# A change to a kernel

A Trainium2 kernel in Tile for eight cores. Each change is traced through the code before it is run; then its result is given, and at the end why.

## The inputs

From the reference program:

~~~python
D_MODEL = 1024
BATCH = 1
SEQ = 2048
DEPTH = 2
CTX_LEN = 256
GRID_W = 64
Q_BLOCK = 128
ROPE_THETA = 10000.0
EPS = 1e-6
A_HEAD_DIM = 128
A_HEADS = D_MODEL // (2 * A_HEAD_DIM)
A_KV_HEADS = A_HEADS // 2
A_WIDTH = A_HEADS * A_HEAD_DIM
A_KV_WIDTH = A_KV_HEADS * A_HEAD_DIM
B_HEAD_DIM = 64
B_HEADS = D_MODEL // (4 * B_HEAD_DIM)
B_QK_WIDTH = B_HEADS * 2 * B_HEAD_DIM
B_WIDTH = B_HEADS * 2 * B_HEAD_DIM
ATTN_WIDTH = A_WIDTH + B_WIDTH
KV_COLS = 2 * A_KV_WIDTH + B_QK_WIDTH + B_WIDTH
ATTN_IN_COLS = KV_COLS + A_WIDTH + B_QK_WIDTH + ATTN_WIDTH
F_GROUPS = 4
F_WIDTH = D_MODEL
F_GROUP_DIM = F_WIDTH // F_GROUPS
N_ATTN_LAYERS = (DEPTH + 1) // 2
N_FOURIER_LAYERS = DEPTH // 2
kernel_name = "hybrid_gqa_diffattn_fourier_dit"
_drawn_inputs = setup_float32
def setup_float32(seed: int = 0) -> dict:
    key = jax.random.key(0)
    ks = jax.random.split(key, 24)
    nrm = lambda k, shape: jax.random.normal(k, shape, dtype=jnp.float32)
    D = D_MODEL
    return {
        "x": nrm(ks[0], (BATCH, SEQ, D)),
        "c": nrm(ks[1], (BATCH, D)),
        "ctx": nrm(ks[2], (BATCH, CTX_LEN, D)),
        "c_ctx": nrm(ks[3], (D,)),
        "ada_w": nrm(ks[4], (DEPTH, D, 3 * D)) * (0.5 * D ** -0.5),
        "ada_b": nrm(ks[5], (DEPTH, 3 * D)) * 0.01,
        "norm_g": 1.0 + 0.02 * nrm(ks[6], (DEPTH, D)),
        "attn_in_w": nrm(ks[7], (N_ATTN_LAYERS, D, ATTN_IN_COLS)) * D ** -0.5,
        "attn_qn_g": 1.0 + 0.02 * nrm(ks[8], (N_ATTN_LAYERS, A_HEAD_DIM)),
        "attn_kn_g": 1.0 + 0.02 * nrm(ks[9], (N_ATTN_LAYERS, A_HEAD_DIM)),
        "lam_q1": 0.1 * nrm(ks[10], (N_ATTN_LAYERS, B_HEAD_DIM)),
        "lam_k1": 0.1 * nrm(ks[11], (N_ATTN_LAYERS, B_HEAD_DIM)),
        "lam_q2": 0.1 * nrm(ks[12], (N_ATTN_LAYERS, B_HEAD_DIM)),
        "lam_k2": 0.1 * nrm(ks[13], (N_ATTN_LAYERS, B_HEAD_DIM)),
        "attn_subln_g": 1.0 + 0.02 * nrm(ks[14], (N_ATTN_LAYERS, 2 * B_HEAD_DIM)),
        "attn_out_w": nrm(ks[15], (N_ATTN_LAYERS, ATTN_WIDTH, D)) * ATTN_WIDTH ** -0.5,
        "fourier_in_w": nrm(ks[16], (N_FOURIER_LAYERS, D, 2 * F_WIDTH)) * D ** -0.5,
        "fourier_out_w": nrm(ks[17], (N_FOURIER_LAYERS, F_WIDTH, D)) * F_WIDTH ** -0.5,
        "final_g": 1.0 + 0.02 * nrm(ks[18], (D,)),
    }
def setup_float32(seed=0):
    import zlib
    import numpy as np
    out = dict(_drawn_inputs(seed))
    spreads = {}
    factors = {'ctx': 4.33,
     'c_ctx': 2.81,
     'ada_b': 6.892,
     'norm_g': 8.0,
     'attn_qn_g': 8.0,
     'attn_kn_g': 8.0,
     'lam_q1': 64.0,
     'lam_k1': 4.906,
     'lam_q2': 64.0,
     'lam_k2': 43.656,
     'attn_subln_g': 31.72,
     'final_g': 8.408}
    for name, (base, spread) in spreads.items():
        noise = np.random.default_rng([zlib.crc32(name.encode()), seed]).standard_normal(out[name].shape)
        drawn = base * np.exp(spread * noise) if base else spread * noise
        out[name] = __import__('jax').numpy.asarray(drawn.astype(out[name].dtype))
    for name, factor in factors.items():
        out[name] = (out[name] * factor).astype(out[name].dtype)
    return out
def setup_inputs():
    return {k: jnp.asarray(v).astype(jnp.bfloat16) for k, v in setup_float32(0).items()}
~~~

## The kernel

This version passes the check below. Parts that the changes do not touch are left out, as marked.

~~~python
import ml_dtypes
import numpy as np
import concourse.bass as bass
import concourse.tile as tile
from concourse import mybir
from concourse.libnrt import get_dma_mask_from_physical, logical_to_physical_core_id
F32 = mybir.dt.float32
BF = mybir.dt.bfloat16
F16 = mybir.dt.float16
AF = mybir.ActivationFunctionType
OP = mybir.AluOpType
AX = mybir.AxisListType
ET = mybir.EngineType
N_CORES = 8
GROUPS = [list(range(8))]
D = 1024
SEQ = 2048
TOK = 256
EPS = 1e-6
ALL = ("core_a", "core_b", "hbm")
def input_shard_spec():
    return {
        "x": (None, ALL, None),
        "ctx": (None, ALL, None),
        "ada_w": (None, None, ALL),
        "ada_b": (None, ALL),
    }
def _rope_tables(dim):
    rows = np.repeat(np.arange(SEQ // 64, dtype=np.float32), 64)
    cols = np.tile(np.arange(64, dtype=np.float32), SEQ // 64)
    quarter = dim // 4
    inv = (10000.0 ** (-np.arange(quarter, dtype=np.float32) / quarter)).astype(np.float32)
    ang = np.stack([rows[:, None] * inv, cols[:, None] * inv], axis=1)
    c, s = np.cos(ang), np.sin(ang)
    C = np.stack([c, c], axis=2).reshape(SEQ, dim)
    S = np.stack([-s, s], axis=2).reshape(SEQ, dim)
    return C.astype(np.float32), S.astype(np.float32)
def _phys(logical):
    return int(logical_to_physical_core_id(logical, node_id_4=0, trn_type="TRN2"))
def _bf(a):
    return np.ascontiguousarray(a).astype(ml_dtypes.bfloat16)
def kernel(tc, ins, outs):
# ... lines 43 to 55 left out
    for r in range(4):
        th = 2 * np.pi * (np.outer(n_, 4 * kp + r) % 2048) / 2048
        tabs.append(np.stack([np.cos(th), -np.sin(th)], axis=1))
    dftn_t = nc.inline_tensor(_bf(np.stack(tabs, axis=1)), name="dftn_tab")
    eye_t = nc.inline_tensor(_bf(np.eye(128)), name="eye_tab")
# ... lines 61 to 65 left out
    with contextlib.ExitStack() as es:
        pers = es.enter_context(tc.sbuf_pool(name="pers", bufs=1))
        work = es.enter_context(tc.sbuf_pool(name="work", bufs=2))
        dram = es.enter_context(tc.tile_pool(name="dramp", bufs=1, space=bass.MemoryType.DRAM))
        def T(shape, dt, name, pool=pers):
            return pool.tile(shape, dt, name=name)
# ... lines 72 to 82 left out
        ctx_sb = work.tile([32, D], BF, name="ctx_sb", bufs=1)
# ... lines 84 to 91 left out
        def load_ada(l):
            ada_w[l] = wpool.tile([128, 8, 384], BF, name="ada_w", tag="ada_w")
            nc.sync.dma_start(out=ada_w[l][:], in_=ins["ada_w"][l].rearrange("(k p) c -> p k c", p=128))
# ... lines 95 to 103 left out
        def wblock(parts, w=None, k0=0, k1=8):
            if w is None:
                w = wpool.tile([128, 8, 512], BF, name="wblk", tag="wblk", bufs=5)
            o = 0
            for c0, n in parts:
                nc.sync.dma_start(
                    out=w[:, k0:k1, o : o + n],
                    in_=w_in[0, k0 * 128 : k1 * 128, c0 : c0 + n].rearrange("(k p) c -> p k c", p=128))
                o += n
            return w
        kvpool_cm = tc.sbuf_pool(name="kv", bufs=1, side="right")
        kvpool = kvpool_cm.__enter__()
        kT_all = kvpool.tile([128, 8, 6, 288], F16, name="kT_all")
        v_all = kvpool.tile([128, 8, 2, 6, 130], BF, name="v_all")
        vc_all = kvpool.tile([128, 2, 6, 130], BF, name="vc_all")
        kT_mine = wpool.tile([128, 6, 288], F16, name="kT_mine")
        v_mine = wpool.tile([128, 2, 6, 130], BF, name="v_mine")
        kcT = kvpool.tile([128, 6, 256], F16, name="kcT")
        vc_mine = wpool.tile([32, 6, 130], BF, name="vc_mine")
        vcD = dram.tile([256, 780], BF, name="vcD")
        qT = kvpool.tile([128, 8, 256], F16, name="qT")
# ... lines 125 to 129 left out
        def allgather(dst, src, pattern, stream):
            with tc.collective(replica_groups=GROUPS, shared_outs=[dst], sems=1, stream=stream) as cc:
                (s,) = cc.sems
                inc = cc.remote_dma_broadcast_einops(dst, src, remote_sem=s, repeat=pattern)
                cc.wait_inc(s, inc, acquire=[dst])
            return cc.last_trigger.ins
        def after_send(trigger):
            with tc.issue_after(trigger):
                return nc.gpsimd.memset(mark[:], 0.0).ins
        @contextlib.contextmanager
        def after(ins):
            traced = nc.cur_bb.bb.instructions
            n = len(traced)
            yield
            for i in traced[n:]:
                if "DMA" in type(i).__name__ and not "Remote" in type(i).__name__:
                    tc.add_manual_dep(
                        i, ins.name,
                        mybir.DependencyInfo(mybir.DependencyClass.Sync, mybir.DependencyReason.DATA))
        def alltoall(dst, src, stream):
            with tc.collective(replica_groups=GROUPS, shared_outs=[dst], sems=1, stream=stream) as cc:
                (s,) = cc.sems
                inc = cc.remote_dma_broadcast_einops(dst, src, remote_sem=s, rearrange="R p S f -> S p R f")
                cc.wait_inc(s, inc, acquire=[dst])
        def rstd_of(dst, ssq, p, n, scale):
            nc.gpsimd.tensor_scalar(dst, ssq, scale, EPS, op0=OP.mult, op1=OP.add)
            nc.gpsimd.tensor_tensor(dst, dst, mhalf[:p, :n], op=OP.pow)
        psS_cm = tc.psum_pool(name="psS", bufs=2)
        psS = psS_cm.__enter__()
        psA_cm = tc.psum_pool(name="psA", bufs=2)
        psA = psA_cm.__enter__()
        def big():
            return psA.tile([128, 512], F32, name="big", tag="big", bufs=4)
        def tp(dt=F16):
            return psA.tile([128, 8, 128], dt, name="tp", tag="tp", bufs=2)
        sc_t = T([128, 8, 2], F32, "sc_t")
        silc = T([128, 8, 2], F16, "silc")
        def silu_c():
            ps = psS.tile([128, 38], BF, name="rt", tag="S")
            nc.tensor.transpose(ps[:], rows[:], identb[0:38, 0:38])
            nc.vector.tensor_copy(cvt[:], ps[:])
            nc.scalar.activation(sc_t[:], cvec, AF.Tanh, scale=0.5)
            nc.vector.scalar_tensor_tensor(sc_t[:], sc_t[:], 1.0, cvec, op0=OP.add, op1=OP.mult)
            nc.vector.tensor_scalar(silc[:], sc_t[:], 0.5, None, op0=OP.mult)
        gateD = [dram.tile([1, D], F32, name=f"gateD{l}") for l in range(2)]
        modsC = [T([128, 8, 6], F32, f"modsC{l}") for l in range(2)]
        mods_mine = [T([128, 6], F32, f"mods_mine{l}") for l in range(2)]
        modv = [m[:].rearrange("p r (j s) -> p (r j) s", s=2) for m in modsC]
        def ada(l):
            ps = big()
            for j in range(3):
                for k in range(8):
                    nc.tensor.matmul(
                        ps[:, 2 * j : 2 * j + 2], ada_w[l][:, k, j * 128 : (j + 1) * 128], silc[:, k, :],
                        start=k == 0, stop=k == 7)
            nc.vector.tensor_tensor(
                mods_mine[l][:].rearrange("p (j s) -> p j s", s=2), ps[:, 0:6].rearrange("p (j s) -> p j s", s=2),
                ada_b[:, l, :].unsqueeze(2).to_broadcast([128, 3, 2]), op=OP.add)
            return allgather(modsC[l][:].rearrange("p r f -> p (r f)"), mods_mine[l][:], "R p f -> S p (R f)", f"ada{l}")
        hT = wpool.tile([128, 8, 288], F16, name="hT")
        ssx = T([128, 3], F32, "ssx")
        rsx = T([128, 3], F32, "rsx")
        xn = wpool.tile([128, 3, D], F16, name="xn", tag="xn")
        nc.vector.memset(hT[:, 0:2, :], 0.0)
        warm = psS.tile([128, 512], F32, name="warm", tag="S")
        def warm_up(n):
            for i in range(n):
                nc.tensor.matmul(
                    warm[:], hT[:, 0, 0:128], hT[:, 0:2, 0:256], start=True, stop=True)
        tabq = T([128, 2, 2, 128], F32, "tabq", wpool)
        tabk = T([128, 2, 2, 128], F32, "tabk", wpool)
        tabqb = T([128, 2, 2, 64], F32, "tabqb", wpool)
        tabkb = rope[:, :, 256:384].rearrange("p t (a b) -> p t a b", a=2)
        w_A = wblock([(0, 256)])
        rope_tabs = []
        with tc.manual_schedule(engines={ET.PE, ET.Activation, ET.DVE}):
            warm_up(10)
            silu_c()
            warm_up(3)
            sent = ada(0)
            warm_up(8)
        with after(after_send(sent)):
            w_kB = wblock([(512, 512)])
            nc.sync.dma_start(out=rope[:], in_=rope_t[bass.ds(pid * 256, 256), :].rearrange("(t p) c -> p t c", p=128))
            nc.sync.dma_start(out=gqk[:, 0], in_=ins["attn_qn_g"][0, :].partition_broadcast(128))
            nc.sync.dma_start(out=gqk[:, 1], in_=ins["attn_kn_g"][0, :].partition_broadcast(128))
            nc.sync.dma_start(out=w_A[:, :, 256:512], in_=w_in[0, :, 256:512].rearrange("(k p) c -> p k c", p=128))
            w_vB = wblock([(1024, 512)])
            subg = T([128, 128], BF, "subg")
            nc.sync.dma_start(out=subg[:], in_=ins["attn_subln_g"][0, :].partition_broadcast(128))
            lamv = T([128, 4, 64], BF, "lamv")
            for i, nm in enumerate(["lam_q1", "lam_k1", "lam_q2", "lam_k2"]):
                nc.sync.dma_start(out=lamv[:, i], in_=ins[nm][0, :].partition_broadcast(128))
            w_qB = wblock([(2048, 512)])
            w_qA = wblock([(1536, 512)])
        with tc.manual_schedule(engines={ET.PE, ET.Activation, ET.DVE}):
            for t in range(3):
                src, p = (x_sb[:, t], 128) if t < 2 else (ctx_sb[:], 32)
                junk = work.tile([128, D], BF, name="junkb", bufs=1)
                nc.scalar.activation(
                    junk[:p], src, AF.Square, scale=D ** -0.5, accum_out=ssx[:p, t : t + 1])
                rstd_of(rsx[:p, t : t + 1], ssx[:p, t : t + 1], p, 1, 1.0)
                nc.vector.tensor_scalar(xn[:p, t], src, rsx[:p, t : t + 1], None, op0=OP.mult)
            xT = [tp() for i in range(2)]
            for t in range(2):
                for k in range(8):
                    nc.tensor.transpose(
                        xT[k // 4].rearrange("p a b -> p (a b)")[:, (k % 4) * 256 + t * 128 : (k % 4) * 256 + (t + 1) * 128],
                        xn[:, t, k * 128 : (k + 1) * 128], ident16[:])
            cT = psS.tile([128, 8, 32], F16, name="cT", tag="S")
            for k in range(8):
                nc.tensor.transpose(cT[:, k], xn[:32, 2, k * 128 : (k + 1) * 128], ident16[:32, :32])
            def mod_cols(l):
                sc = T([128, 8, 2], F32, f"sc{l}")
                nc.vector.scalar_tensor_tensor(
                    sc[:], modv[l][:, 8:16], 1.0, ngc[:, l, :].unsqueeze(2).to_broadcast([128, 8, 2]),
                    op0=OP.add, op1=OP.mult)
                return modv[l][:, 0:8], sc
            sh0, sc0 = mod_cols(0)
            for k in (0, 4, 1, 5, 2, 6, 3, 7):
                src = xT[k // 4].rearrange("p a b -> p (a b)")[:, (k % 4) * 256 : (k % 4 + 1) * 256]
                a, b = sc0[:, k, 0:1], sh0[:, k, 0:1]
                if k < 4:
                    nc.vector.tensor_scalar(hT[:, k, 0:256], src, a, b, op0=OP.mult, op1=OP.add)
                else:
                    nc.scalar.activation(hT[:, k, 0:256], src, AF.Identity, bias=b, scale=a)
            mc = wpool.tile([128, 8, 32], F32, name="mc")
            nc.vector.tensor_tensor(mc[:], cT[:], sc0[:, :, 1:2].to_broadcast([128, 8, 32]), op=OP.mult)
            nc.vector.tensor_tensor(hT[:, :, 256:288], mc[:], sh0[:, :, 1:2].to_broadcast([128, 8, 32]), op=OP.add)
            def rope_tables():
                for tab, gi, sc in ((tabk, 1, 1.0), (tabq, 0, 128.0 ** -0.5)):
                    for t in range(2):
                        nc.vector.scalar_tensor_tensor(
                            tab[:, t, 0], rope[:, t, 0:128], sc, gqk[:, gi], op0=OP.mult, op1=OP.mult
                        )
                        o4 = tab[:, t, 1].rearrange("p (a h q) -> p a h q", a=2, h=2)
                        r4 = rope[:, t, 128:256].rearrange("p (a h q) -> p a h q", a=2, h=2)
                        g4 = gqk[:, gi].rearrange("p (a h q) -> p a h q", a=2, h=2)
                        for h in range(2):
                            nc.vector.scalar_tensor_tensor(
                                o4[:, :, h], r4[:, :, h], sc, g4[:, :, 1 - h], op0=OP.mult, op1=OP.mult
                            )
                for t in range(2):
                    nc.vector.tensor_scalar(
                        tabqb[:, t], rope[:, t, 256:384].rearrange("p (a b) -> p a b", a=2), 0.125, None, op0=OP.mult
                    )
            rope_tables()
        def proj(w, c0, n, t):
            p = 128 if t < 2 else 32
            ps = big()
            for k in range(8):
                nc.tensor.matmul(
                    ps[:p, 0:n], hT[:, k, t * 128 : t * 128 + p], w[:, k, c0 : c0 + n], start=k == 0, stop=k == 7)
            return ps
        NB = 4
        scr = wpool.tile([128, 3, 4, 128], F32, name="scr", tag="xn")
        def new_r16():
            return wpool.tile([128, 8, 128], F16, name="r16", tag="r16", bufs=5)
        def heads(ps, p, n):
            return ps[:p, 0 : n * 128].rearrange("p (h d) -> p h d", d=128)
        def part_B(r16, ps, p, t, tabB):
            pv = heads(ps, p, NB)
            t1 = scr[:, 0]
            t2 = scr[:, 1]
            nc.vector.tensor_tensor(
                t1.rearrange("p h (s d) -> p (h s) d", d=64),
                pv.rearrange("p h (s d) -> p (h s) d", d=64),
                tabB[:, t, 0].unsqueeze(1).to_broadcast([128, 2 * NB, 64]),
                op=OP.mult,
            )
            kb = pv.rearrange("p h (s a f q) -> p (h s) a f q", s=2, f=2, q=16)
            ob = t2.rearrange("p h (s a f q) -> p (h s) a f q", s=2, f=2, q=16)
            sb5 = tabB[:, t, 1].rearrange("p (a f q) -> p a f q", f=2, q=16)
            for f in range(2):
                nc.vector.tensor_tensor(
                    ob[:, :, :, f], kb[:, :, :, 1 - f],
                    sb5[:, :, f].unsqueeze(1).to_broadcast([128, 2 * NB, 2, 16]), op=OP.mult)
            nc.vector.tensor_tensor(r16[:, :NB], t1, t2, op=OP.add)
        def part_A(r16, ps, p, nA, t, tabA):
            pv = heads(ps, p, nA)
            kn = wpool.tile([128, 4, 128], F32, name="kn", tag="kn", bufs=2)
            ss = work.tile([128, 4], F32, name="ss")
            rs = work.tile([128, 4], F32, name="rs")
            junk = work.tile([128, 128], F32, name="junk2")
            for h in range(nA):
                nc.scalar.activation(junk[:p], pv[:, h], AF.Square, accum_out=ss[:p, h : h + 1])
            rstd_of(rs[:p, :nA], ss[:p, :nA], p, nA, 1.0 / 128)
            return lambda: part_A2(r16, pv, kn, rs, p, nA, t, tabA)
        def part_A2(r16, pv, kn, rs, p, nA, t, tabA):
            n = NB + nA
# ... lines 320 to 327 left out
            t2 = wpool.tile([128, 4, 128], F32, name="t2a", tag="t2a")
# ... lines 329 to 334 left out
            for f in range(2):
                nc.gpsimd.tensor_tensor(
                    o5[:, :, :, f], k5[:, :, :, 1 - f],
                    s5[:, :, f].unsqueeze(1).to_broadcast([128, nA, 2, 32]), op=OP.mult)
            nc.gpsimd.tensor_tensor(r16[:, NB:n], t1[:, :nA], t2[:, :nA], op=OP.add)
        def transpose_heads(r16, p, h0, h1, dst):
            ps = tp(F16)
            for h in range(h0, h1):
                nc.tensor.transpose(ps[:, h, :p], r16[:p, h], ident16[:p, :p])
            nc.scalar.copy(dst[:, h0:h1], ps[:, h0:h1, :p])
        with tc.manual_schedule(engines={ET.PE, ET.Activation, ET.DVE}):
            kr = [new_r16() for t in range(3)]
            P3 = (128, 128, 32)
            def kA_mm(t):
                return part_A(kr[t], proj(w_A, 0, 256, t), 128, 2, t, tabk)
            def kB_mm(t):
                part_B(kr[t], proj(w_kB, 0, 512, t), 128, t, tabkb)
            def k_T(t, h0, h1):
                transpose_heads(kr[t], P3[t], h0, h1, kT_mine[:, :, t * 128 : t * 128 + P3[t]])
            def v_mm(t):
                dst = v_mine[:, t]
                ps = proj(w_vB, 0, 512, t)
                nc.scalar.copy(dst[:, 0:4, 0:128], heads(ps, P3[t], 4))
                ps = proj(w_A, 256, 256, t)
                nc.vector.tensor_copy(dst[:, 4:6, 0:128], heads(ps, P3[t], 2))
            def ctx_mm():
                cols = [(w_A, 0, 256), (w_kB, 0, 512), (w_A, 256, 256), (w_vB, 0, 512)]
                ps = [big(), big()] + [psS.tile([128, 512], F32, name="cv", tag="S") for i in range(2)]
                for k in range(8):
                    for j, (w, c0, n) in enumerate(cols):
                        nc.tensor.matmul(
                            ps[j][32 * j : 32 * j + 32, 0:n], hT[:, k, 256:288], w[:, k, c0 : c0 + n],
                            start=k == 0, stop=k == 7)
                nc.vector.tensor_copy(kr[2][:32, 0:4], ps[1][32:64, 0:512].rearrange("p (h d) -> p h d", d=128))
                nc.scalar.copy(vc_mine[:, 0:4, 0:128], ps[3][96:128, 0:512].rearrange("p (h d) -> p h d", d=128))
                nc.scalar.copy(vc_mine[:, 4:6, 0:128], ps[2][64:96, 0:256].rearrange("p (h d) -> p h d", d=128))
                return part_A(kr[2], ps[0], 32, 2, 2, None)
            def mm8(ps, w, t, k0=0, k1=8):
                for k in range(k0, k1):
                    nc.tensor.matmul(
                        ps[:], hT[:, k, t * 128 : (t + 1) * 128], w[:, k, :], start=k == 0, stop=k == 7)
            qr = [new_r16() for t in range(2)]
            def qB_mm(t):
                ps = psS.tile([128, 512], F32, name="qB", tag="S")
                mm8(ps, w_qB, t)
                part_B(qr[t], ps, 128, t, tabqb)
            rot0 = kA_mm(0)
            rot1 = kA_mm(1)
            kB_mm(0)
            rot0()
            kB_mm(1)
            rot1()
            k_T(0, 0, 4)
            rot2 = ctx_mm()
            rot2()
            k_T(1, 0, 4)
            k_T(0, 4, 6)
            v_mm(0)
            k_T(2, 0, 6)
            k_T(1, 4, 6)
            v_mm(1)
            qB_mm(0)
            qB_mm(1)
        sent = allgather(kT_all[:].rearrange("p r h t -> p r (h t)"), kT_mine[:].rearrange("p h t -> p (h t)"),
                         "R p f -> S p R f", "k")
        w_g = [None, None]
        with after(after_send(sent)):
            w_g[0] = wblock([(2560, 512)])
        nc.vector.tensor_copy(kcT[:].rearrange("p h (r t) -> p h r t", r=8),
                              kT_all[:, :, :, 256:288].rearrange("p r h t -> p h r t"))
        sent = allgather(v_all[:].rearrange("p r t h d -> p r (t h d)"), v_mine[:].rearrange("p t h d -> p (t h d)"),
                         "R p f -> S p R f", "v")
        fing = T([128, D], BF, "fing")
        last_load = after_send(sent)
        with after(last_load):
            w_g[1] = wblock([(3072, 512)])
            load_ada(1)
            nc.sync.dma_start(out=fing[:], in_=ins["final_g"][:].partition_broadcast(128))
        allgather(vcD[:], vc_mine[:].rearrange("p h d -> p (h d)"), "R p f -> S (R p) f", "vc")
        sublnf = T([128, 128], F32, "sublnf")
        nc.vector.tensor_scalar(sublnf[:], subg[:], 0.5 * (1.0 - 0.2), None, op0=OP.mult)
        gB = [(False, h, (h, h)) for h in range(4)]
        gA = [(True, 4 + j, (4 + 2 * j, 5 + 2 * j)) for j in range(2)]
        groups = [gB[0], gA[0], gB[1], gA[1], gB[2], gB[3]]
        def q_op(g, u, cols):
            isA, kv, qh = g
            if isA:
                return qT[:, qh[u], cols]
            return qT[64 * u : 64 * u + 64, qh[u], cols]
        def k_rows(g, u):
            return slice(0, 128) if g[0] else slice(64 * u, 64 * u + 64)
        mx_of, mrow_of = {}, {}
        def s_chunk(gi, t, ch, between=None):
            g = groups[gi]
            n = 512 if ch < 4 else 256
            if (gi, t) not in mx_of:
                mx_of[gi, t] = work.tile([128, 2, 5], F32, name="mx", bufs=6)
            pss = [psS.tile([128, 512], F32, name="S", tag="S") for u in range(2)]
            for u in range(2):
                r = k_rows(g, u)
                lhs = q_op(g, u, slice(t * 128, (t + 1) * 128))
                if ch < 4:
                    rhs = kT_all[r, 2 * ch : 2 * ch + 2, g[1], 0:256]
                else:
                    rhs = kcT[r, g[1], :]
                nc.tensor.matmul(pss[u][:, :n], lhs, rhs, start=True, stop=True)
            for u in range(2):
                nc.vector.tensor_reduce(mx_of[gi, t][:, u, ch : ch + 1], pss[u][:, :n], axis=AX.X, op=OP.max)
                if between:
                    between()
        mm_of = {}
        def m_max(gi, t):
            mm_of[gi, t] = work.tile([128, 2], BF, name="mm", bufs=4)
            nc.vector.tensor_reduce(mm_of[gi, t][:], mx_of[gi, t][:], axis=AX.X, op=OP.max)
        def m_rows(gi, t):
            ps = psS.tile([128, 2, 128], F32, name="mps", tag="S")
            for u in range(2):
                nc.tensor.matmul(
                    ps[:, u], mm_of[gi, t][:, u : u + 1].to_broadcast([128, 128]), identb[:], start=True, stop=True)
            if gi not in mrow_of:
                mrow_of[gi] = work.tile([128, 512], BF, name="mrow", bufs=3)
            nc.vector.tensor_scalar(
                mrow_of[gi][:].rearrange("p (u t c) -> p u t c", u=2, t=2)[:, :, t], ps[:], -1.0, None, op0=OP.mult)
        LEAD = 18
        chunks = [(g, t, ch) for g in range(6) for t in range(2) for ch in range(5)]
        with after(last_load):
            nc.sync.dma_start(out=vc_all[:].rearrange("p t h d -> p t (h d)"),
                              in_=vcD[:].rearrange("(t p) f -> p t f", p=128))
        with tc.manual_schedule(engines={ET.PE, ET.Activation, ET.DVE}):
            qps = [None, None]
            gps = [None, None]
            qa2 = [None, None]
            def q_A(t, k0, k1):
                if k0 == 0:
                    qps[t] = big()
                mm8(qps[t], w_qA, t, k0, k1)
                if k1 == 8:
                    qa2[t] = part_A(qr[t], qps[t], 128, 4, t, tabq)
            def q_T(t, h0):
                transpose_heads(qr[t], 128, h0, h0 + 4, qT[:, :, t * 128 : (t + 1) * 128])
            def gate(t, half, k0, k1):
                cs = slice(512 * half, 512 * half + 512)
                if k0 == 0:
                    gps[t] = big()
                ps = gps[t]
                mm8(ps, w_g[half], t, k0, k1)
                if k1 == 8:
                    th = work.tile([128, 512], F32, name="junk")
                    nc.scalar.activation(th[:], ps[:], AF.Tanh, scale=0.5)
                    nc.scalar.copy(gs[:, t, cs], ps[:])
                    nc.gpsimd.tensor_tensor(th[:], th[:], gs[:, t, cs], op=OP.mult)
                    nc.gpsimd.tensor_tensor(gs[:, t, cs], gs[:, t, cs], th[:], op=OP.add)
                if half == 1 and k1 == 8:
                    gB_ = gs[:, t, 512:1024].rearrange("p (h d) -> p h d", d=128)
                    nc.gpsimd.tensor_tensor(
                        gB_, gB_, sublnf[:].unsqueeze(1).to_broadcast([128, 4, 128]), op=OP.mult)
            q_T(0, 0)
            fill = [lambda k=k: q_A(0, k, k + 2) for k in (0, 2, 4, 6)]
            fill += [lambda k=k: q_A(1, k, k + 2) for k in (0, 2, 4, 6)]
            fill[4] = lambda: (q_T(1, 0), q_A(1, 0, 2))
            fill[5] = lambda: (qa2[0](), q_A(1, 2, 4))
            for h in range(2):
                fill += [lambda t=t, h=h, k=k: gate(t, h, k, k + 2) for t in range(2) for k in (0, 2, 4, 6)]
            fill.insert(13, lambda: qa2[1]())
            fill.insert(19, lambda: q_T(0, 4))
            fill.insert(26, lambda: q_T(1, 4))
            def between():
                if fill:
                    fill.pop(0)()
            for c in chunks[:LEAD]:
                s_chunk(*c, between=between)
                if c[2] == 4:
                    m_max(c[0], c[1])
                    m_rows(c[0], c[1])
            while fill:
                between()
            ada(1)
        lam2 = T([128, 2], F32, "lam2")
        lamj = T([128, 64], F32, "lamj")
        neglam = T([128, 1], F32, "neglam")
        for i in range(2):
            nc.vector.tensor_tensor_reduce(
                lamj[:], lamv[:, 2 * i], lamv[:, 2 * i + 1], 1.0, 0.0, OP.mult, OP.add, lam2[:, i : i + 1]
            )
        nc.scalar.activation(lam2[:], lam2[:], AF.Exp)
        nc.vector.scalar_tensor_tensor(neglam[:], lam2[:, 1:2], -0.2, lam2[:, 0:1], op0=OP.add, op1=OP.subtract)
        psA_cm.__exit__(None, None, None)
        wpool_cm.__exit__(None, None, None)
        w2_cm = tc.sbuf_pool(name="w2", bufs=1, reuse_waits="tile")
        w2 = w2_cm.__enter__()
        psB_cm = tc.psum_pool(name="psB", bufs=1, reuse_waits="tile")
        psB = psB_cm.__enter__()
        def k_tile(g, u, pr, i):
            r = k_rows(g, u)
            if pr < 8:
                return kT_all[r, pr, g[1], i * 128 : (i + 1) * 128]
            return kcT[r, g[1], i * 128 : (i + 1) * 128]
        def v_tile(g, pr, i):
            if pr < 8:
                return v_all[:, pr, i, g[1], 0:129]
            return vc_all[:, i, g[1], 0:129]
        st_of = {}
        def sel_round(gi, pr):
            g = groups[gi]
            mr = mrow_of[gi]
            ps = [psB.tile([128, 512], F32, name=f"ST{b}", tag=f"ST{b}", bufs=2) for b in range(2)]
            st_of[gi, pr] = ps
            for b in range(2):
                r = slice(64 * b, 64 * b + 64)
                rhs = mr[r, :] if g[0] else mr[r, b * 256 : (b + 1) * 256].unsqueeze(1).to_broadcast([64, 2, 256])
                nc.tensor.matmul(ps[b][:], selB[r], rhs, start=True, stop=False)
        def st_round(gi, pr):
            g = groups[gi]
            ps = st_of.pop((gi, pr))
            if g[0]:
                for i in range(2):
                    nc.tensor.matmul(
                        ps[i][:], k_tile(g, 0, pr, i), qT[:, g[2][0] : g[2][0] + 2, :].rearrange("p h t -> p (h t)"),
                        start=False, stop=True)
            else:
                for i in range(2):
                    for u in range(2):
                        nc.tensor.matmul(
                            ps[u][:, i * 256 : (i + 1) * 256], k_tile(g, u, pr, i), q_op(g, u, slice(0, 256)),
                            start=False, stop=i == 1)
            pt = [work.tile([128, 512], BF, name=f"PT{b}", bufs=4) for b in range(2)]
            for b in range(2):
                nc.scalar.activation(pt[b][:], ps[b][:], AF.Exp)
            return pt
        def pv_round(gi, pr, pt, U):
            g = groups[gi]
            for a in range(2):
                for b in range(2):
                    i, u = (a, b) if g[0] else (b, a)
                    for t in range(2):
                        nc.tensor.matmul(
                            U[u][:, t * 129 : (t + 1) * 129],
                            pt[a][:, b * 256 + t * 128 : b * 256 + (t + 1) * 128],
                            v_tile(g, pr, i),
                            start=pr == 0 and i == 0 and t == 0,
                            stop=pr == 8 and i == 1 and t == 1,
                        )
        def fold_gate(eng, w, l, k):
            return eng.tensor_tensor(w[:, k], w[:, k], gbc[:, l], op=OP.mult).ins
        def og_transpose(t, k0, k1, ps=None):
            if ps is None:
                ps = psS.tile([128, 8, 128], BF, name="ogp", tag="S")
            for k in range(k0, k1):
                nc.tensor.transpose(ps[:, k], og[:, t, k * 128 : (k + 1) * 128], identb[:])
            dst, src = ogT[:, k0:k1, t * 128 : (t + 1) * 128], ps[:, k0:k1]
            if t == 0:
                nc.vector.tensor_copy(dst, src)
            else:
                nc.scalar.copy(dst, src)
        def post_last(gi, U):
            c = 512 + groups[gi][1] * 128
            uv = [U[u][:, 0:258].rearrange("p (t c) -> p t c", t=2) for u in range(2)]
            rl = [work.tile([128, 2], F32, name=f"rl{u}") for u in range(2)]
            o = work.tile([128, 2, 128], F32, name="ob")
            sq = work.tile([128, 2, 128], F32, name="obsq")
            vs = work.tile([128, 2], F32, name="obv")
            for u in range(2):
                nc.vector.reciprocal(rl[u][:], uv[u][:, :, 128])
            for t in range(2):
                nc.scalar.activation(o[:, t], uv[0][:, t, 0:128], AF.Copy, scale=rl[0][:, t : t + 1])
            nc.vector.tensor_scalar(rl[1][:], rl[1][:], neglam[:, 0:1], None, op0=OP.mult)
            for t in range(2):
                nc.vector.scalar_tensor_tensor(
                    o[:, t], uv[1][:, t, 0:128], rl[1][:, t : t + 1], o[:, t], op0=OP.mult, op1=OP.add)
                nc.scalar.activation(
                    sq[:, t], o[:, t], AF.Square, scale=128.0 ** -0.5, accum_out=vs[:, t : t + 1])
            nc.vector.tensor_scalar(vs[:], vs[:], EPS, None, op0=OP.add)
            nc.gpsimd.tensor_tensor(vs[:], vs[:], mhalf[:, 0:2], op=OP.pow)
            for t in range(2):
                nc.vector.scalar_tensor_tensor(
                    og[:, t, c : c + 128], o[:, t], vs[:, t : t + 1], gs[:, t, c : c + 128], op0=OP.mult, op1=OP.mult)
        def post(gi, U):
            g = groups[gi]
            us = work.tile([128, 2, 258], F32, name="us")
# ... lines 614 to 616 left out
            rl = work.tile([128, 2, 2], F32, name="rl")
# ... lines 618 to 626 left out
            else:
                c = 512 + g[1] * 128
                nc.gpsimd.tensor_scalar(rl[:, 1], rl[:, 1], neglam[:, 0:1], None, op0=OP.mult)
                o = work.tile([128, 2, 128], F32, name="ob")
                sq = work.tile([128, 2, 128], F32, name="obsq")
                vs = work.tile([128, 2], F32, name="obv")
                for t in range(2):
                    nc.gpsimd.tensor_scalar(o[:, t], uv[:, 0, t, 0:128], rl[:, 0, t : t + 1], None, op0=OP.mult)
                    nc.gpsimd.tensor_scalar(
                        uv[:, 1, t, 0:128], uv[:, 1, t, 0:128], rl[:, 1, t : t + 1], None, op0=OP.mult)
                    nc.gpsimd.tensor_tensor(o[:, t], o[:, t], uv[:, 1, t, 0:128], op=OP.add)
                def rest():
                    for t in range(2):
                        nc.scalar.activation(sq[:, t], o[:, t], AF.Square, accum_out=vs[:, t : t + 1])
                    rstd_of(vs[:], vs[:], 128, 2, 1.0 / 128)
                    for t in range(2):
                        nc.gpsimd.tensor_scalar(o[:, t], o[:, t], vs[:, t : t + 1], None, op0=OP.mult)
                        nc.gpsimd.tensor_tensor(og[:, t, c : c + 128], o[:, t], gs[:, t, c : c + 128], op=OP.mult)
                later.append(rest)
        later = []
        rowq = []
        rounds = [(g, pr) for g in range(6) for pr in range(9)]
        todo = list(chunks[LEAD:])
        pts, U_of = {}, {}
        with tc.manual_schedule(engines={ET.PE, ET.Activation, ET.DVE, ET.Pool}):
            def s_next():
                c = todo.pop(0)
                s_chunk(*c)
                if c[2] == 4:
                    m_max(c[0], c[1])
                    rowq.append(c[:2])
            def pv(i):
                gi, pr = rounds[i]
                if pr == 0:
                    U_of[gi] = [psB.tile([128, 512], F32, name=f"U{u}", tag=f"U{u}") for u in range(2)]
                pv_round(gi, pr, pts.pop(i), U_of[gi])
                if i == 0:
                    with after(nc.cur_bb.bb.instructions[-1]):
                        load_second()
                if 14 <= i < 46 and i % 4 == 2:
                    fold_gate(nc.gpsimd, wo, 0, (i - 14) // 4)
                if pr == 4 and later:
                    later.pop()()
                if gi == 5 and pr in (6, 7):
                    og_transpose(pr - 6, 0, 7)
                if pr == 8:
                    (post if gi < 4 else post_last)(gi, U_of[gi])
            wo = w2.tile([128, 8, D], BF, name="wo", tag="wo")
            wfi = w2.tile([128, 8, 2 * D], BF, name="wfi", tag="wfi")
            gbc = w2.tile([128, 2, D], F32, name="gbc")
            tabn = w2.tile([128, 4, 4, 2, 512], BF, name="tabn")
            dgt = w2.tile([128, 2, 512], BF, name="dgt")
            def load_second():
                nc.sync.dma_start(out=wo[:], in_=w_out[0].rearrange("(k p) c -> p k c", p=128))
                for l in range(2):
                    nc.sync.dma_start(out=gateD[l][0, :].rearrange("(k p) -> p k", p=128), in_=modv[l][:, 16:24, 0])
                    nc.sync.dma_start(out=gbc[:, l], in_=gateD[l][0, :].partition_broadcast(128))
                nc.sync.dma_start(out=wfi[:], in_=wf_in[0].rearrange("(k p) c -> p k c", p=128))
                nc.sync.dma_start(out=dgt[:], in_=dftg_t[:].rearrange("(k p) c -> p k c", p=128))
                nc.sync.dma_start(out=tabn[:], in_=dftn_t[:].rearrange("(i p) r a k -> p i r a k", p=128))
            for b in range(28):
# ... lines 688 to 702 left out
                if 0 < b:
                    if not crosses:
                        pv(i - 2)
                    pv(i - 1)
                while rowq:
                    m_rows(*rowq.pop(0))
        psB_cm.__exit__(None, None, None)
        psS_cm.__exit__(None, None, None)
# ... lines 711 to 713 left out
        def L(shape, dt, name, tag=None):
            return l1.tile(shape, dt, name=name, tag=tag or name)
# ... lines 716 to 719 left out
        def cbig():
            return psC.tile([128, 512], F32, name="cbig", tag="cbig", bufs=6)
        def ctp():
            return psT.tile([128, 8, 128], BF, name="ctp", tag="ctp", bufs=2)
        def pair():
            return [cbig(), cbig()]
        def mean_square(ps, ss, rs):
            for c in range(2):
                junk = work.tile([128, 512], F32, name="junk")
                nc.scalar.activation(
                    junk[:], ps[c][:], AF.Square, scale=D ** -0.5, accum_out=ss[:, c : c + 1])
            nc.vector.scalar_tensor_tensor(rs, ss[:, 0:1], EPS, ss[:, 1:2], op0=OP.add, op1=OP.add)
            return nc.gpsimd.tensor_tensor(rs, rs, mhalf[:, 0:1], op=OP.pow).ins
        x1h = L([128, 2, D], BF, "x1h")
# ... lines 734 to 741 left out
        def norm(t, ps):
            powered.append(mean_square(ps, ss1[:, t, 0:2], ss1[:, t, 2:3]))
            rs = ss1[:, t, 2:3]
            nc.vector.tensor_scalar(xn1[:, t, 0:512], ps[0][:], rs, None, op0=OP.mult)
            nc.scalar.activation(xn1[:, t, 512:1024], ps[1][:], AF.Copy, scale=rs)
        def mod(t):
            pt = [ctp(), ctp()]
            for k in range(8):
                nc.tensor.transpose(pt[k // 4][:, k % 4], xn1[:, t, k * 128 : (k + 1) * 128], identb[:])
            for k in (0, 4, 1, 5, 2, 6, 3, 7):
                a, b = sc1[:, k, 0:1], sh1[:, k, 0:1]
                dst, src = h1T[t][:, k], pt[k // 4][:, k % 4]
                if k < 4:
                    nc.vector.tensor_scalar(dst, src, a, b, op0=OP.mult, op1=OP.add)
                else:
                    nc.scalar.activation(dst, src, AF.Identity, bias=b, scale=a)
        def keep_x1(t):
            nc.scalar.copy(x1h[:, t, 0:512], cb[t][0][:])
            nc.vector.tensor_copy(x1h[:, t, 512:1024], cb[t][1][:])
        def u_mm(t):
            ps = pair()
            for ct in range(8):
                for k in range(8):
                    nc.tensor.matmul(
                        ps[ct // 4][:, (ct % 4) * 128 : (ct % 4 + 1) * 128], wfi[:, k, ct * 128 : (ct + 1) * 128], h1T[t][:, k],
                        start=k == 0, stop=k == 7)
            return ps
        def u_out(t, ps):
            nc.scalar.copy(uT[t][:, 0:4].rearrange("p c t -> p (c t)"), ps[0][:])
            nc.vector.tensor_copy(uT[t][:, 4:8].rearrange("p c t -> p (c t)"), ps[1][:])
# ... lines 772 to 789 left out
        def g_proj(q):
# ... lines 791 to 799 left out
            th = work.tile([128, 512], F32, name="junk")
            nc.scalar.activation(th[:], ps[:], AF.Tanh, scale=0.5)
            nc.vector.scalar_tensor_tensor(
                gT[:, q * 2 : q * 2 + 2, :].rearrange("p c t -> p (c t)"), th[:], 1.0, ps[:],
                op0=OP.add, op1=OP.mult)
        def radix4(t, eng):
            X = abr[t][:].rearrange("p (m i) (a c) -> p m i a c", m=4, a=2)
            e_, o_, d_, f_ = (L([128, 2, 2, 128], BF, f"{nm}{t}", tag=f"{nm}_") for nm in "eodf")
            z = zr[t]
            eng.tensor_tensor(d_[:], X[:, 0], X[:, 2], op=OP.subtract)
            eng.tensor_tensor(f_[:], X[:, 1], X[:, 3], op=OP.subtract)
            nc.vector.tensor_tensor(e_[:], X[:, 0], X[:, 2], op=OP.add)
            nc.vector.tensor_tensor(o_[:], X[:, 1], X[:, 3], op=OP.add)
            nc.vector.tensor_tensor(z[:, 0], e_[:], o_[:], op=OP.add)
            nc.vector.tensor_tensor(z[:, 2], e_[:], o_[:], op=OP.subtract)
            nc.vector.tensor_tensor(z[:, 1, :, 0], d_[:, :, 0], f_[:, :, 1], op=OP.subtract)
            nc.vector.tensor_tensor(z[:, 1, :, 1], d_[:, :, 1], f_[:, :, 0], op=OP.add)
            nc.vector.tensor_tensor(z[:, 3, :, 0], d_[:, :, 0], f_[:, :, 1], op=OP.add)
            nc.vector.tensor_tensor(z[:, 3, :, 1], d_[:, :, 1], f_[:, :, 0], op=OP.subtract)
        fs = [L([128, 8, 32, 4], BF, f"fs{t}") for t in range(2)]
        fg = [L([128, 8, 128], BF, f"fg{t}") for t in range(2)]
        ns = {}
        def dft_n(t, tt):
            if t not in ns:
                ns[t] = pair()
            ps = ns[t]
            for r in (0, 2, 1, 3):
                for i in range(2):
                    for a in range(2):
                        nc.tensor.matmul(
                            ps[r // 2][:, (r % 2) * 256 : (r % 2 + 1) * 256], zr[tt][:, r, i, a],
                            tabn[:, 2 * i + tt, r, a, t * 256 : (t + 1) * 256],
                            start=tt == 0 and r % 2 == 0 and i == 0 and a == 0,
                            stop=tt == 1 and r % 2 == 1 and i == 1 and a == 1)
        def dft_out(t):
            for r in (0, 2):
                dst = fs[t][:].rearrange("p d j r -> p r (d j)")[:, r : r + 2]
                src = ns[t][r // 2][:].rearrange("p (r c) -> p r c", r=2)
                if r == 0:
                    nc.scalar.mul(dst, src, 0.5 / SEQ ** 0.5)
                else:
                    nc.vector.tensor_scalar(dst, src, 0.5 / SEQ ** 0.5, None, op0=OP.mult)
            alltoall(fr[t][:], fs[t][:].rearrange("p d j r -> p d (j r)"), f"f{t}")
        def gate_f(t, h):
            ks = slice(4 * h, 4 * h + 4)
            nc.vector.tensor_tensor(fg[t][:, ks], fr[t][:, ks], gT[:, ks, t * 128 : (t + 1) * 128], op=OP.mult)
        with tc.manual_schedule(engines={ET.PE, ET.Activation, ET.DVE}):
            cb = [pair() for t in range(2)]
            def cb_mm(t, c, k0, k1):
                cs = slice(c * 512, (c + 1) * 512)
                if k0 == 0:
                    nc.tensor.matmul(cb[t][c][:], identb[:], x_sb[:, t, cs], start=True, stop=False)
                for k in range(k0, k1):
                    nc.tensor.matmul(
                        cb[t][c][:], ogT[:, k, t * 128 : (t + 1) * 128], wo[:, k, cs], start=False, stop=k == 7)
# ... lines 855 to 862 left out
            wfo = w2.tile([128, 8, D], BF, name="wfo", tag="wo")
# ... lines 864 to 868 left out
            for k in range(4):
                f = fold_gate(nc.gpsimd, wfo, 1, k)
                tc.add_manual_dep(f, powered[1].name, mybir.DependencyInfo(
# ... lines 872 to 903 left out
        oE = w2.tile([128, 2, 2, 8, 512], BF, name="oE", tag="wfi")
        ov = out[0].rearrange("(r t p) (c d) -> t c p r d", t=2, p=128, c=2)
        with tc.collective(replica_groups=GROUPS, shared_outs=[oE[:]], sems=4, stream="o") as cc:
            cbo = []
            with tc.manual_schedule(engines={ET.PE, ET.Activation, ET.DVE}):
                for t in range(2):
                    cbo.append(pair())
                    for c in range(2):
                        cs = slice(c * 512, (c + 1) * 512)
# ... lines 913 to 927 left out
            for t in range(2):
                for c in range(2):
                    cs = slice(c * 512, (c + 1) * 512)
                    for arm in tc.SwitchCoreId(engines=[ET.Pool, ET.SP], n=128):
                        me = arm.logical % 8
                        root = _phys(arm.logical - me)
# ... lines 934 to 953 left out
~~~

## The check

Each version is built for the chip and then run in the instruction-level simulator with its race detector on. The run must end, and the outputs must be finite and agree with the reference within bounds. A version can fail by a data race, a semaphore race, a deadlock, NaN or inf, wrong values, a read of memory that it has not written, or a refusal by the build. The simulator fills memory that was never written with NaN and refuses most reads of bytes that still belong to an earlier tile. Tile gives a tile its slot at its first write; tiles of one tag take their slots in the order in which the code first writes them, while other ready work may be reordered; a deadlock over slots is found when the kernel is built. The race detector takes semaphore waits and drains, with what follows from them, as order. Queue order serves between TensorE's matmuls and transposes, except in the row-tile case below; on another engine it does not order a compute instruction's write after an earlier compute instruction's read, whatever the distance. It also counts as data races, when nothing orders them, two engines on one PSUM bank and 32-partition quadrant, reads included; two matmuls from different row tiles of one tiling mode into one bank and quadrant; and two Pool instructions in which different Q7 cores both read or both write the same 16 partitions, the cores being counted from each operand's start partition. A wait on an engine's compute instruction covers its earlier compute instructions. Most reads of SBUF or PSUM bytes last written under another tensor's name are refused, padding included.

## Change 1, to the kernel above

~~~diff
--- before.py
+++ after.py
@@ -222,7 +222,7 @@
                 nc.sync.dma_start(out=lamv[:, i], in_=ins[nm][0, :].partition_broadcast(128))
             w_qB = wblock([(2048, 512)])
             w_qA = wblock([(1536, 512)])
-        with tc.manual_schedule(engines={ET.PE, ET.Activation, ET.DVE}):
+        with tc.manual_schedule(engines={ET.PE, ET.Activation, ET.DVE, ET.Pool}):
             for t in range(3):
                 src, p = (x_sb[:, t], 128) if t < 2 else (ctx_sb[:], 32)
                 junk = work.tile([128, D], BF, name="junkb", bufs=1)
@@ -412,7 +412,9 @@
             nc.sync.dma_start(out=fing[:], in_=ins["final_g"][:].partition_broadcast(128))
         allgather(vcD[:], vc_mine[:].rearrange("p h d -> p (h d)"), "R p f -> S (R p) f", "vc")
         sublnf = T([128, 128], F32, "sublnf")
-        nc.vector.tensor_scalar(sublnf[:], subg[:], 0.5 * (1.0 - 0.2), None, op0=OP.mult)
+        lam2 = T([128, 2], F32, "lam2")
+        lamj = T([128, 64], F32, "lamj")
+        neglam = T([128, 1], F32, "neglam")
         gB = [(False, h, (h, h)) for h in range(4)]
         gA = [(True, 4 + j, (4 + 2 * j, 5 + 2 * j)) for j in range(2)]
         groups = [gB[0], gA[0], gB[1], gA[1], gB[2], gB[3]]
@@ -489,6 +491,13 @@
                     nc.gpsimd.tensor_tensor(
                         gB_, gB_, sublnf[:].unsqueeze(1).to_broadcast([128, 4, 128]), op=OP.mult)
             q_T(0, 0)
+            nc.vector.tensor_scalar(sublnf[:], subg[:], 0.5 * (1.0 - 0.2), None, op0=OP.mult)
+            for i in range(2):
+                nc.vector.tensor_tensor_reduce(
+                    lamj[:], lamv[:, 2 * i], lamv[:, 2 * i + 1], 1.0, 0.0, OP.mult, OP.add, lam2[:, i : i + 1]
+                )
+            nc.scalar.activation(lam2[:], lam2[:], AF.Exp)
+            nc.vector.scalar_tensor_tensor(neglam[:], lam2[:, 1:2], -0.2, lam2[:, 0:1], op0=OP.add, op1=OP.subtract)
             fill = [lambda k=k: q_A(0, k, k + 2) for k in (0, 2, 4, 6)]
             fill += [lambda k=k: q_A(1, k, k + 2) for k in (0, 2, 4, 6)]
             fill[4] = lambda: (q_T(1, 0), q_A(1, 0, 2))
@@ -498,8 +507,14 @@
             fill.insert(13, lambda: qa2[1]())
             fill.insert(19, lambda: q_T(0, 4))
             fill.insert(26, lambda: q_T(1, 4))
+            for f in fill[:4]:
+                f()
+            del fill[:4]
+            n_fill = len(fill)
+            calls = []
             def between():
-                if fill:
+                calls.append(0)
+                while n_fill - len(fill) < n_fill * len(calls) // (2 * LEAD):
                     fill.pop(0)()
             for c in chunks[:LEAD]:
                 s_chunk(*c, between=between)
@@ -507,17 +522,8 @@
                     m_max(c[0], c[1])
                     m_rows(c[0], c[1])
             while fill:
-                between()
+                fill.pop(0)()
             ada(1)
-        lam2 = T([128, 2], F32, "lam2")
-        lamj = T([128, 64], F32, "lamj")
-        neglam = T([128, 1], F32, "neglam")
-        for i in range(2):
-            nc.vector.tensor_tensor_reduce(
-                lamj[:], lamv[:, 2 * i], lamv[:, 2 * i + 1], 1.0, 0.0, OP.mult, OP.add, lam2[:, i : i + 1]
-            )
-        nc.scalar.activation(lam2[:], lam2[:], AF.Exp)
-        nc.vector.scalar_tensor_tensor(neglam[:], lam2[:, 1:2], -0.2, lam2[:, 0:1], op0=OP.add, op1=OP.subtract)
         psA_cm.__exit__(None, None, None)
         wpool_cm.__exit__(None, None, None)
         w2_cm = tc.sbuf_pool(name="w2", bufs=1, reuse_waits="tile")
~~~

### Trace

1. Hunks in the diff's order.
 a. `manual_schedule(engines={ET.PE, ET.Activation, ET.DVE, ET.Pool})` on the block of norm, `hT` and rope tables. It fixes the order of the Pool instructions there: `rstd_of` into `rsx`.
 b. `sublnf`'s write leaves its old place; `lam2`, `lamj`, `neglam` are named earlier, same shapes, same pool `pers`.
 c. After `q_T(0, 0)`: the `sublnf` scale, two `tensor_tensor_reduce`, the Exp, and the `neglam` combination, now in the manual block on DVE and ACT.
 d. The first four `fill` entries run at once and are deleted; `between` pops by a quota from `n_fill` and `calls`. It touches the order of `qT`, `gs`, and tags `big`, `tp`, `S`.
 e. The tail drains with `fill.pop(0)()`; the old lambda block is removed.

2. Hunk a. Pool work in the block, as printed, is `nc.gpsimd.tensor_scalar(dst, ssq, ...)` then `tensor_tensor(..., op=OP.pow)`, for t = 0, 1, 2. Could a fixed Pool order form a cycle? From this block each pair needs only `ssx[:p, t]` from the ACT Square of the same t, and its consumer is the DVE `tensor_scalar` into `xn`. ACT issues Square 0, 1, 2 without needing any `rsx`. `junkb` has one slot, but its only writers are these Squares on ACT. The modulation columns come after the transposes, and the Pool does not need them inside the block. No cycle: closed by the absence of any Pool operand produced later than its own t.

3. Hunks b and c, operands. `subg` and `lamv` are loaded under `after(after_send(sent))` in the ada(0) stage, well before the attention block in code order. `lamj` is written by both reduces on DVE, a write after write that Tile tracks by tile history. `lam2[:, 0:1]` and `[:, 1:2]` are written before the Exp reads `lam2`. All are SBUF operands starting at partition 0. `neglam` is first read in `post`/`post_last`, later. `sublnf` is first read by `gate(t, 1, ...)` with k1 == 8, on Pool, after its write. These bytes are all written under their own names before their reads.

4. Hunk c, neighbours and waits. On DVE the small operations stand between `q_T(0,0)`, whose copy is on ACT, and the first reduce over S. On ACT the Exp follows that copy and waits for the two reduces only. Neither waits for something after itself. Removing the old block removes no wait that another reader used, since `neglam`'s readers still depend on its write.

5. Hunk d, the list. Initially: 0-3 `q_A(0,..)`, 4-7 `q_A(1,..)`, 8-11 `gate(0,0)`, 12-15 `gate(1,0)`, 16-19 `gate(0,1)`, 20-23 `gate(1,1)`: 24 entries. `insert(13)` puts `qa2[1]` at 13, `insert(19)` puts `q_T(0, 4)` at 19, `insert(26)` puts `q_T(1, 4)` at the end, 26. That is 27 entries. After the four are run and deleted, 23 remain, so `n_fill` = 23; `q_T(0, 4)` is the 16th to pop and `q_T(1, 4)` the 23rd.

6. Slots under the new pace. `q_A(0,...)` takes one `big`, released once `qa2[0]()` in old index 5 has run. The pops keep their old sequence, so the `big` and `tp` tags are first written in the old sequence, four and two slots. `pss` takes both slots of `S` before its matmuls, and no remaining fill entry allocates from `psS`. No slot cycle appears.

7. Quota by hand. `between` is called twice per chunk, 36 calls in all; pops after call c are 23·c // 36. c = 1: 0. c = 2: 46//36 = 1, so old index 4, `q_T(1, 0)`, runs in chunk 0. c = 18: 414//36 = 11. c = 20: 460//36 = 12. c = 25: 575//36 = 15. c = 26: 598//36 = 16. c = 36: 23, and the list is empty.

8. Are q's transposes ahead of the S matmuls that read them? For group 0, t = 0, `qT[..., 0, 0:128]` comes from `q_T(0, 0)` before the loop. For t = 1, chunk 5 reads `qT[:, 0, 128:256]` after 10 calls; `q_T(1, 0)` ran at call 2. Good for group 0.

9. Group 1 is `gA[0]`, `(True, 4, (4, 5))`. Chunk 10 is (1, 0, 0): `s_chunk` issues its matmuls before its own `between` calls, thus after 20 calls. Its operand is `return qT[:, qh[u], cols]` with qh = 4 and 5, columns 0:128. These bytes are written by `nc.scalar.copy(dst[:, h0:h1], ...)` in `q_T(0, 4)`, h0 = 4, h1 = 8. By step 7 that is pop 16, at call 26, inside chunk 12. After call 20 only 12 pops are done, through old index 15.

10. Does the old pace meet this? Old index 19 popped at call 20, the last call of chunk 9, exactly before chunk 10. The old list left no slack, and the new quota moves it six calls later.

11. Can anything else have written `qT[:, 4:8, 0:128]`? `q_T(0, 0)` writes heads 0:4; `q_T(1, 0)` writes heads 0:4 at columns 128:256. No other printed write to `qT[:, 4:8, 0:128]` exists, and the omitted lines 125 to 129 stand before the transposes. Could Tile restore the order? Dependencies come from the accesses as traced: the matmul reads before the copy is traced, so the copy becomes a write after that read. PE's order is also fixed by `manual_schedule`. The read thus comes first on every schedule.

12. Second instance: chunk 15 is (1, 1, 0), after 30 calls, 690//36 = 19 pops. It reads `qT[:, 4, 128:256]`, whose writer `q_T(1, 4)` pops at call 36, after chunk 17's matmuls. The chunks 10 to 12 and 15 to 17 all read unwritten columns.

13. What are the bytes? `qT` lives in `kvpool`, one buffer on the right side, so they are fresh bytes, filled with NaN. They go into `pss`, then `mx` if the read itself is not stopped. NaN is the consequence; the unwritten read is what comes first.

14. Weighing. Hunks a, b, c and e close. Hunk d certainly makes chunk 10's matmul read q heads that nothing has written yet. The forecast is a read of never-written memory, with NaN on the way as the alternative label.

Verdict before the run: it reads memory that it has not written, or goes out of bounds (chance of passing: 3 in 100).

### Result

The version read memory that it had not written, or went out of bounds.

~~~text
concourse.bass_interp.WorkerFailure: Worker process crashed during simulation: 2 (exit code 1), 3 (exit code 1), 4 (exit code 1), 5 (exit code 1), 6 (exit code 1), 7 (exit code 1), 8 (exit code 1)
Worker 2 raised RuntimeError: Attempt to read data for sbuf tensor qT_147 (id: 25) accessed memory that's uninitialized
(The other workers' errors are in this exception's `raised`, and on stderr.)
~~~

## Trying a fix

Steps 9 and 12 found this fault: the uninitialized sbuf tensor qT_147 that worker 2 reads is `qT`, first at chunk 10. Under the quota, `q_T(0, 4)` needs list index 15 or lower and `q_T(1, 4)` index 22 or lower; their two insert lines set both.

~~~diff
--- before.py
+++ after.py
@@ -506,6 +506,6 @@
                 fill += [lambda t=t, h=h, k=k: gate(t, h, k, k + 2) for t in range(2) for k in (0, 2, 4, 6)]
             fill.insert(13, lambda: qa2[1]())
-            fill.insert(19, lambda: q_T(0, 4))
-            fill.insert(26, lambda: q_T(1, 4))
+            fill.insert(15, lambda: q_T(0, 4))
+            fill.insert(21, lambda: q_T(1, 4))
             for f in fill[:4]:
                 f()
~~~

`q_T(0, 4)` becomes pop 12, at call 19, before chunk 10 follows call 20. `q_T(1, 4)` becomes pop 18, at call 29, before chunk 15 follows call 30. Both still follow `qa2[0]` and `qa2[1]`, and the first writes within `tp` and within `big` keep their order and counts. The transposes split gate accumulations, but in another bank. The remaining risk is a second fault in left-out lines, such as those of `part_A2`. Chance of passing: 88 in 100.

The patched version passed the check.

The run bears out that both transposes now come early enough; it does not test the deadlines themselves, and it was not made on a chip. The patch cures the fault: in chunks 10 to 12 and 15 to 17 the reads now follow their writes. It keeps the quota and gives up only the old place of the two transposes among the gate matmuls. Each has one call of slack, so a larger `LEAD`, a shorter `fill` or an entry put in ahead of them needs a recount. No run tested the other hunks alone.

## Why change 1 failed

The check's rule decides: bytes must be written before they are read. The old `between`, with one entry per call, protected these reads by list index alone, with no slack for `q_T(0, 4)`.

A chip could be harmed (not run): leftover bytes can give a wrong row maximum. With `attn_qn_g` and `attn_kn_g` scaled by 8, the Exp after a bad shift can overflow; part of `part_A2` is left out.

The trace in hindsight. Steps 7, 9, 11 and 12 decided it and hold. Recounted: 24 + 3 − 4 = 23 entries; 598 // 36 = 16; 690 // 36 = 19; 805 // 36 = 22 at call 35, so the last pop is call 36. One clause of step 6 is false: a tile gets its slot at its first write, so the two `pss` tiles take their `S` slots at their matmuls and not before them; the step's conclusion stands. Step 11 set aside the left-out lines 125 to 129 by position alone; the failing run settles that they do not fill the bytes first read. Step 13's doubt is settled too: the read is stopped before any NaN spreads. The second fault, that of step 12, is absent from the patched version, where `q_T(1, 4)` is the 18th pop: 644 // 36 = 17 at call 28 and 667 // 36 = 18 at call 29.

To carry over. When a change replaces one-per-call interleaving of queued work by a quota, recount at which call each entry that produces data now runs, and compare it with the first instruction that reads that data.
